# A change to a kernel

A Trainium2 kernel in Tile for eight cores. Each change is traced through the code before it is run; then its result is given, and at the end why.

## The inputs

From the reference program:

~~~python
D_MODEL = 1024
BATCH = 1
SEQ = 1024
DEPTH = 1
D_MIX = D_MODEL
D_RWKV = D_MIX // 2
D_S5 = D_MIX - D_RWKV
RWKV_HEAD = 64
N_RWKV_HEADS = D_RWKV // RWKV_HEAD
LORA_W = 64
LORA_A = 64
LORA_G = 128
S5_CH = 16
N_S5_GROUPS = D_S5 // S5_CH
S5_STATE = 64
D_FF = ((8 * D_MODEL // 3 + 255) // 256) * 256
D_SHIFT = 3 * D_RWKV + LORA_W + LORA_A + LORA_G
D_IN = D_SHIFT + D_S5
NORM_EPS = 1e-6
LNX_EPS = 64e-5
DT_MIN = 1e-3
DT_MAX = 1e-1
kernel_name = "hybrid_rwkv7_s5_adaln_block"
~~~

The reference program's inputs, by name, type and shape, before any split over the cores:

~~~text
x: bfloat16 [1, 1024, 1024]
c: bfloat16 [1, 1024]
w_ada: bfloat16 [1, 1024, 6144]
b_ada: bfloat16 [1, 6144]
w_in: bfloat16 [1, 1024, 2304]
mu_shift: bfloat16 [1, 1792]
rw_w0: bfloat16 [1, 512]
rw_w2: bfloat16 [1, 64, 512]
rw_a0: bfloat16 [1, 512]
rw_a2: bfloat16 [1, 64, 512]
rw_g2: bfloat16 [1, 128, 512]
rw_k_k: bfloat16 [1, 512]
rw_k_a: bfloat16 [1, 512]
rw_r_k: bfloat16 [1, 8, 64]
rw_lnx_w: bfloat16 [1, 512]
rw_lnx_b: bfloat16 [1, 512]
s5_a_re: bfloat16 [1, 32, 64]
s5_a_im: bfloat16 [1, 32, 64]
s5_log_dt: bfloat16 [1, 32]
s5_b_re: bfloat16 [1, 32, 64, 16]
s5_b_im: bfloat16 [1, 32, 64, 16]
s5_c_re: bfloat16 [1, 32, 16, 64]
s5_c_im: bfloat16 [1, 32, 16, 64]
s5_d: bfloat16 [1, 32, 16]
s5_w_glu: bfloat16 [1, 512, 512]
s5_b_glu: bfloat16 [1, 512]
s5_gain: bfloat16 [1, 512]
w_out: bfloat16 [1, 1024, 1024]
ffn_w_gate: bfloat16 [1, 1024, 2816]
ffn_w_up: bfloat16 [1, 1024, 2816]
ffn_w_down: bfloat16 [1, 2816, 1024]
final_gain: bfloat16 [1024]
~~~

## The kernel

This version passes the check below. Parts that the changes do not touch are left out, as marked.

~~~python
import math
from contextlib import ExitStack
import numpy as np
import concourse.bass as bass
import concourse.tile as tile
from concourse import mybir
from concourse.kernels.custom_comms.mesh import (
    tile_mesh_allgather_device,
    tile_mesh_alltoall_device,
)
F32, BF = mybir.dt.float32, mybir.dt.bfloat16
AF = mybir.ActivationFunctionType
OP = mybir.AluOpType
AX = mybir.AxisListType
C8 = ("core_a", "core_b", "hbm")
GROUPS = [list(range(8))]
C0 = 0.5 * math.exp(-0.5)
INV2PI = 1.0 / (2.0 * math.pi)
MAGIC = 12582912.0
D, T, FF, NF = 1024, 1024, 2816, 22
NI = 152
NCB, NCF = NI + 1920, 536
def tables(nc):
    p = np.arange(128)[:, None]
    s = p % 64
    q = np.arange(128)[None, :]
    t = np.arange(64)[None, :]
    cb = np.zeros((128, NCB), np.float32)
    cb[:, 0:128] = np.eye(128)
    cb[0:32, 128:132] = (p % 4 == np.arange(4))[0:32]
    cb[0:64, 132:140] = (p % 8 == np.arange(8))[0:64]
    cb[0:4, 140:144] = 0.125 * np.eye(4)
    cb[0:8, 144:152] = 0.125 * np.eye(8)
    c = cb[:, NI:]
    c[0:64, 1856:1920] = np.eye(64) - 1.0 / 64
    c[:, 0:64] = s == t
    for m in range(4):
        c[:, 64 + 64 * m:128 + 64 * m] = (t > s) if m % 2 == 0 else (t >= s)
    c[:, 320:384] = t < s
    blk = lambda j: (s >> j) == (t >> j)
    for j in range(6):
        c[:, 384 + 64 * j:448 + 64 * j] = blk(j + 1) & ~blk(j)
    for g in range(4):
        for k in range(16):
            c[64 + 16 * g + k, 768 + 240 * g + 112 + k] = 1.0
    for j in range(128):
        c[j % 16, 1728 + j] = 1.0
    cf = np.zeros((128, NCF), np.float32)
    same = (p // 64) == (q // 64)
    cf[:, 0:128] = -C0 * (same & (q >= p))
    cf[:, 128:256] = -C0 * (same & (q > p))
    cf[:, 256:384] = -C0 * (same & (q < p))
    cf[0:64, 384] = -C0
    cf[64:128, 385] = -C0
    cf[:, 386] = -C0 * (s[:, 0] + 1)
    cf[:, 387] = C0 * (s[:, 0] + 1)
    cf[:, 388] = -C0 * s[:, 0]
    cf[:, 389] = C0 * (s[:, 0] - 63)
    cf[:, 390] = -64 * C0
    cf[:, 391:400] = np.arange(9)
    cf[:, 400:408] = np.arange(7, -1, -1)
    cf[:, 408:536] = np.arange(1, 129)
    cb = np.ascontiguousarray(cb.astype(mybir.dt.np(BF)))
    return nc.inline_tensor(cb, name="const_bf"), nc.inline_tensor(cf, name="const_f32")
def input_shard_spec():
    v = (None, C8)
    return {
        "c": v, "w_ada": (None, C8, None),
        "rw_w0": v, "rw_a0": v, "rw_k_k": v, "rw_k_a": v, "rw_lnx_w": v, "rw_lnx_b": v,
        "rw_r_k": (None, C8, None),
        "rw_w2": (None, None, C8), "rw_a2": (None, None, C8), "rw_g2": (None, None, C8),
        "s5_a_re": (None, C8, None), "s5_a_im": (None, C8, None), "s5_log_dt": v,
        "s5_b_re": (None, C8, None, None), "s5_b_im": (None, C8, None, None),
        "s5_c_re": (None, C8, None, None), "s5_c_im": (None, C8, None, None),
        "s5_d": (None, C8, None),
    }
def kernel(tc, ins, outs):
    nc = tc.nc
    out = outs[0]
    V, A, G, PE, SP = nc.vector, nc.scalar, nc.gpsimd, nc.tensor, nc.sync
    es = ExitStack()
    with es:
        P = es.enter_context(tc.tile_pool(name="persist", bufs=1))
        M_es = es.enter_context(ExitStack())
        M = M_es.enter_context(tc.tile_pool(name="mid", bufs=1))
        pss = es.enter_context(tc.tile_pool(name="ps", bufs=2, space=bass.MemoryType.PSUM))
        def sm(name, shape, dt=F32, tag="sm"):
            return pss.tile(shape, dt, name=name, tag=tag, bufs=2 if tag == "sm" else 3)
        def pt(shape, dt, name):
            return P.tile(shape, dt, name=name)
        def mm(o, l, r, start=True, stop=True):
            return PE.matmul(o, lhsT=l, rhs=r, start=start, stop=stop, skip_group_check=True)
        def tt(e, o, a, b, op):
            return e.tensor_tensor(out=o, in0=a, in1=b, op=op)
        def stt(e, o, a, s, b, op0, op1, **kw):
            return e.scalar_tensor_tensor(out=o, in0=a, scalar=s, in1=b, op0=op0, op1=op1, **kw)
        def ts(e, o, a, s1, s2=None, op0=OP.mult, op1=None):
            if op1 is None:
                return e.tensor_scalar(out=o, in0=a, scalar1=s1, scalar2=None, op0=op0)
            return e.tensor_scalar(out=o, in0=a, scalar1=s1, scalar2=s2, op0=op0, op1=op1)
        def after(a, b):
            tc.add_manual_dep(a.ins, b.ins.name, mybir.DependencyInfo(
                mybir.DependencyClass.NoSync, mybir.DependencyReason.DATA), reason="order")
        pid = SP.partition_id()
        F_es = es.enter_context(ExitStack())
        F = F_es.enter_context(tc.tile_pool(name="ffnw", bufs=1, side="right"))
        FB = 9
        wgate = F.tile([128, 8, FB * 128], BF, name="wgate")
        wup = F.tile([128, 8, FB * 128], BF, name="wup")
        E_es = es.enter_context(ExitStack())
        E = E_es.enter_context(tc.tile_pool(name="early", bufs=1, side="right"))
        def mt(shape, dt, name):
            return M.tile(shape, dt, name=name)
        def et(shape, dt, name):
            return E.tile(shape, dt, name=name)
        c_bf = et([128, 1], BF, "c_bf")
        SP.dma_start(out=c_bf[:], in_=ins["c"][0, :].rearrange("(p o) -> p o", o=1))
        wada = E.tile([128, 6144], BF, name="wada")
        SP.dma_start(out=wada[:, 0:2048], in_=ins["w_ada"][0, :, 0:2048])
        bada1 = E.tile([4, 512], BF, name="bada1")
        A.dma_start(out=bada1[:], in_=ins["b_ada"][0, 0:2048].rearrange("(b f) -> b f", f=512))
        cb_d, cf_d = tables(nc)
        idt = pt([128, NI], BF, "idt")
        A.dma_start(out=idt[:], in_=cb_d[:, 0:NI])
        ident = idt[:, 0:128]
        sel4, sel8 = idt[0:32, 128:132], idt[0:64, 132:140]
        ei4, ei8 = idt[0:4, 140:144], idt[0:8, 144:152]
        xb = E.tile([128, 8, D], BF, name="xb", tag="xb")
        for i in range(4):
            SP.dma_start(out=xb[:, 2 * i:2 * i + 2, :],
                         in_=ins["x"][0, 256 * i:256 * i + 256, :].rearrange("(n p) d -> p n d", p=128))
        spar = mt([128, 3, 2], BF, "spar")
        for n, k in enumerate(["s5_a_re", "s5_a_im"]):
            G.dma_start(out=spar[:, n, :], in_=ins[k][0].rearrange("(q h) p -> (h p) q", h=2))
        for h in range(2):
            G.dma_start(out=spar[h * 64:(h + 1) * 64, 2, :],
                        in_=ins["s5_log_dt"][0:1, :].rearrange("o (q h) -> o h q", h=2)[:, h, :].to_broadcast([64, 2]))
        sb = mt([128, 2, 2, 16], BF, "sb")
        for n, k in enumerate(["s5_b_re", "s5_b_im"]):
            G.dma_start(out=sb[:, n], in_=ins[k][0].rearrange("(q h) p c -> (h p) q c", h=2))
        scn = mt([64, 2, 2, 64], BF, "scn")
        for n, k in enumerate(["s5_c_re", "s5_c_im"]):
            G.dma_start(out=scn[:, n], in_=ins[k][0].rearrange("g c p -> (g c) p").unsqueeze(1).to_broadcast([64, 2, 64]))
        sd = mt([16, 4], BF, "sd")
        A.dma_start(out=sd[:], in_=ins["s5_d"][0].rearrange("g c -> c g"))
        mu = et([128, 4], BF, "mu")
        V.memset(mu[:], 0.0)
        c4 = et([128, 16], BF, "c4")
        c8 = et([128, 64], BF, "c8")
        V.memset(c4[:], 0.0)
        V.memset(c8[:], 0.0)
        A.activation(c4[:, 0:16:5], c_bf[:].to_broadcast([128, 4]), AF.Silu)
        A.activation(c8[:, 0:64:9], c_bf[:].to_broadcast([128, 8]), AF.Silu)
        ada1 = E.tile([4, 512], BF, name="ada1")
        ada2 = E.tile([8, 512], BF, name="ada2")
        adaG1 = E.tile([32, 512], BF, name="adaG1")
        adaG2 = M.tile([64, 512], BF, name="adaG2")
        pa = sm("pa", [128, 512], F32, "rb")
        for b in range(4):
            mm(pa[0:4, :], c4[:, 4 * b:4 * b + 4], wada[:, b * 512:(b + 1) * 512], b == 0, False)
        mm(pa[0:4, :], ei4, bada1[:], False, True)
        with tc.high_priority():
            A.copy(out=ada1[:], in_=pa[0:4, :])
            A.copy(out=mu[0:1, 0:1], in_=ada1[0:1, 0:1])
        tile_mesh_allgather_device(tc, adaG1[:], ada1[:], "R p f -> S (R p) f", replica_groups=GROUPS)
        mus = ins["mu_shift"][0, :].rearrange("(p o) -> p o", o=1)
        SP.dma_start(out=mu[0:64, 0:1], in_=mus[bass.ds(pid * 64, 64), :])
        SP.dma_start(out=mu[64:128, 0:1], in_=mus[bass.ds(pid * 64 + 512, 64), :])
        SP.dma_start(out=mu[0:64, 1:2], in_=mus[bass.ds(pid * 64 + 1024, 64), :])
        SP.dma_start(out=mu[:, 2:4], in_=ins["mu_shift"][0, 1536:1792].rearrange("(n p) -> p n", p=128))
        win = E.tile([128, 8, 512], BF, name="win", tag="win")
        w_in = ins["w_in"][0].rearrange("(n p) c -> p n c", p=128)
        SP.dma_start(out=win[:, :, 256:512], in_=w_in[:, :, 1536:1792])
        for n in range(3):
            SP.dma_start(out=win[:, :, n * 64:(n + 1) * 64], in_=w_in[:, :, bass.ds(pid * 64 + n * 512, 64)])
        SP.dma_start(out=win[:, :, 192:256], in_=w_in[:, :, bass.ds(pid * 64 + 1792, 64)])
        cf_t = mt([128, NCF], F32, "cf_t")
        SP.dma_start(out=cf_t[:], in_=cf_d[:, :])
        cb_t = mt([128, NCB - NI], BF, "cb_t")
        SP.dma_start(out=cb_t[:], in_=cb_d[:, NI:NCB])
        SP.dma_start(out=wada[:, 2048:6144], in_=ins["w_ada"][0, :, 2048:6144])
        bada2 = E.tile([8, 512], BF, name="bada2")
        SP.dma_start(out=bada2[:], in_=ins["b_ada"][0, 2048:6144].rearrange("(b f) -> b f", f=512))
        w2a2 = mt([128, 128], BF, "w2a2")
        V.memset(w2a2[:], 0.0)
        SP.dma_start(out=w2a2[0:64, 0:64], in_=ins["rw_w2"][0])
        SP.dma_start(out=w2a2[64:128, 64:128], in_=ins["rw_a2"][0])
        w0a0 = mt([1, 128], BF, "w0a0")
        SP.dma_start(out=w0a0[:, 0:64], in_=ins["rw_w0"][:, :])
        SP.dma_start(out=w0a0[:, 64:128], in_=ins["rw_a0"][:, :])
        g2 = mt([128, 64], BF, "g2")
        SP.dma_start(out=g2[:], in_=ins["rw_g2"][0])
        vec5 = mt([128, 5, 64], BF, "vec5")
        for n, k in enumerate(["rw_k_k", "rw_k_a", "rw_lnx_w", "rw_lnx_b"]):
            SP.dma_start(out=vec5[:, n, :], in_=ins[k][0:1, :].to_broadcast([128, 64]))
        SP.dma_start(out=vec5[:, 4, :], in_=ins["rw_r_k"][0].to_broadcast([128, 64]))
        KK, KA, LNW, LNB, RK = (vec5[:, n:n + 1, :] for n in range(5))
        KAn = mt([128, 1, 64], BF, "KAn")
        ones1 = pt([1, 128], BF, "ones1")
# ... lines 200 to 208 left out
        cen = cb_t[:, 1856:1920]
        tris = [cf_t[:, k * 128:(k + 1) * 128] for k in range(3)]
        chind = cf_t[:, 384:386]
        bias = cf_t[:, 386:391]
        t17 = cf_t[:, 391:408]
        tk = cf_t[:, 408:536]
        hT = E.tile([128, 8, T], BF, name="hT")
        ss = et([128, 8], F32, "ss")
        rs = et([128, 8], F32, "rs")
        sq = E.tile([128, D], BF, name="sq")
        sq2 = E.tile([128, D], BF, name="sq2")
        for i in range(8):
            if i % 2 == 0:
                A.activation(sq[:], xb[:, i, :], AF.Square, accum_out=ss[:, i:i + 1])
            else:
                last_sq = stt(V, sq2[:], xb[:, i, :], 1.0, xb[:, i, :], OP.mult, OP.mult, accum_out=ss[:, i:i + 1])
                sl = slice(i - 1, i + 1)
                ts(G, rs[:, sl], ss[:, sl], 1.0 / D, 1e-6, OP.mult, OP.add)
                tt(G, rs[:, sl], rs[:, sl], nhalf[:, sl], OP.pow)
                for i2 in (i - 1, i):
                    xn = E.tile([128, D], BF, name="xn", tag="xn", bufs=2)
                    last_xn = ts(V, xn[:], xb[:, i2, :], rs[:, i2:i2 + 1])
                    px = sm("px", [128, 8, 128], BF, "ra")
                    for d in range(8):
                        last_px = PE.transpose(px[:, d, :], xn[:, d * 128:(d + 1) * 128], ident)
                    e_ = hT[:, :, i2 * 128:(i2 + 1) * 128]
                    if i2 % 2 == 0:
                        A.copy(out=e_, in_=px[:])
                    else:
                        V.tensor_copy(out=e_, in_=px[:])
        sp32 = mt([128, 3, 2], F32, "sp32")
        after(V.tensor_copy(out=sp32[:], in_=spar[:]), last_sq)
        are, aim = sp32[:, 0, :], sp32[:, 1, :]
        dt_ = et([128, 2], F32, "dt_")
# ... lines 243 to 246 left out
        stt(V, cyc[:], dt_[:], INV2PI, aim, OP.mult, OP.mult)
        def frac(e, o, i, add, tmp):
            ts(e, o, i, add, None, OP.add)
            ts(e, tmp, o, MAGIC, -MAGIC, OP.add, OP.add)
            tt(e, o, o, tmp, OP.subtract)
# ... lines 252 to 276 left out
        pw9 = mt([128, 2, 2, 17], F32, "pw9")
        A.activation(pw9[:], ph9[:], AF.Sin, scale=2 * math.pi)
        A.activation(rot[:], rot[:], AF.Sin, scale=2 * math.pi)
        for r in range(2):
            tt(V, pw9[:, r], pw9[:, r], mag[:], OP.mult)
        V.tensor_copy(out=r8[:].unsqueeze(2), in_=mag[:, :, 8:9])
        pm = sm("pm", [128, 16], F32, "rb")
        for k in range(4):
            mm(pm[:, k:16:4], adaG1[:, k * 128:(k + 1) * 128], sel4)
        modm = et([128, 8], F32, "modm")
        shb = et([128, 8], BF, "shb")
        A.copy(out=shb[:], in_=pm[:, 0:8])
        ts(V, modm[:], pm[:, 8:16], 1.0, None, OP.add)
        wins = E.tile([128, 8, 512], BF, name="wins")
        for d in range(8):
            if d % 4 == 3:
                A.activation(wins[:, d, :], win[:, d, :], AF.Identity, scale=modm[:, d:d + 1])
            else:
                ts(V, wins[:, d, :], win[:, d, :], modm[:, d:d + 1])
        mu32 = et([128, 2, 4], F32, "mu32")
        after(V.tensor_copy(out=mu32[:, 0, :], in_=mu[:]), last_xn)
        after(ts(V, KAn[:], KA, -1.0), last_xn)
        ts(V, mu32[:, 1, :], mu[:], -1.0, 1.0, OP.mult, OP.add)
        pzb = sm("pzb", [128, 4], F32, "rb")
        for n in range(4):
            for d in range(8):
                mm(pzb[:, n:n + 1], win[:, d, n * 128:(n + 1) * 128], shb[:, d:d + 1], d == 0, d == 7)
        zbias = et([128, 2, 4], F32, "zbias")
        V.tensor_copy(out=zbias[:, 0, :], in_=pzb[:])
        tt(V, zbias[:, 1, :], zbias[:, 0, :], mu32[:, 0, :], OP.mult)
        zza = pt([128, 4, 128], BF, "zza")
        ya = pt([128, 4, 128], BF, "ya")
        zt = {n: mt([128, T], BF, "z%d" % n) for n in range(4)}
        zl = et([128, 4], F32, "zl")
        def project(h, order):
            for n in order:
                pz = sm("pz", [128, 512], F32, "ra" if h == 0 else "rb")
                c_ = slice(h * 512, (h + 1) * 512)
                t1 = E.tile([128, 512], F32, name="t1", tag="t1", bufs=2)
                for d in range(8):
                    mm(pz[:], wins[:, d, n * 128:(n + 1) * 128], hT[:, d, c_], d == 0, d == 7)
                A.activation(t1[:], pz[:], AF.Identity, scale=mu32[:, 1, n:n + 1], bias=zbias[:, 0, n:n + 1])
                if h == 0:
                    tt(V, zt[n][:, 0:1], t1[:, 0:1], zbias[:, 1, n:n + 1], OP.subtract)
                    V.tensor_copy(out=zl[:, n:n + 1], in_=pz[:, 511:512])
                else:
                    stt(V, zt[n][:, 512:513], zl[:, n:n + 1], mu32[:, 0, n:n + 1], t1[:, 0:1], OP.mult, OP.add)
                stt(V, zt[n][:, h * 512 + 1:h * 512 + 512], pz[:, 0:511], mu32[:, 0, n:n + 1], t1[:, 1:512], OP.mult, OP.add)
        zA, zB, zC, zD = zt[0], zt[1], zt[2], zt[3]
        project(0, [1])
        project(1, [1])
        project(0, [2, 0, 3])
        pa2 = sm("pa2", [128, 512], F32, "rb")
        for b in range(8):
            mm(pa2[0:8, :], c8[:, 8 * b:8 * b + 8], wada[:, (b + 4) * 512:(b + 5) * 512], b == 0, False)
        mm(pa2[0:8, :], ei8, bada2[:], False, True)
        A.copy(out=ada2[:], in_=pa2[0:8, :])
        tile_mesh_allgather_device(tc, adaG2[:], ada2[:], "R p f -> S (R p) f", replica_groups=GROUPS)
        TA = mt([128, 4, 8, 64], BF, "TA")
        BH = mt([128, 8, 64], BF, "BH")
        KH = mt([128, 8, 64], BF, "KH")
        rkv = mt([128, 8, 192], BF, "rkv")
        vc = mt([128, 8, 64], BF, "vc")
        DC = mt([128, 16], F32, "DC")
        LG = mt([128, 8, 64], BF, "LG")
        BG = mt([128, 8, 64], F32, "BG")
        ys = pt([64, T], BF, "ys")
        first = [True]
        def wt(hf, shape, dt, name):
            return (M if hf == 0 and first[0] else M2).tile(shape, dt, name=name, tag=name + str(hf))
        def b64(a):
            return a.unsqueeze(2).to_broadcast([128, 4, 64])
        def rwkv(hf):
            i0 = hf * 4
            def rm(name, shape, dt=F32):
                return sm(name, shape, dt, "ra" if hf == 0 else "rb")
            c_ = slice(hf * 512, (hf + 1) * 512)
# ... lines 354 to 448 left out
            LM = wt(hf, [128, 4, 64], BF, "LM")
# ... lines 450 to 464 left out
            CH = [(i, c) for i in range(4) for c in range(2)]
# ... lines 466 to 471 left out
            Q = wt(hf, [128, 4, 64], BF, "Q")
# ... lines 473 to 479 left out
            for j in range(1, 6):
                yield
                O = wt(hf, [128, 4, 64], BF, "O%d" % j)
# ... lines 483 to 500 left out
                Q = Qn
# ... lines 502 to 535 left out
            for i, c in CH:
# ... lines 537 to 539 left out
                stp = M2.tile([128, 64], F32, name="stp", tag="stp%d" % hf, bufs=2)
# ... lines 541 to 562 left out
        ha, hb = rwkv(0), rwkv(1)
# ... lines 564 to 569 left out
        V.reciprocal(out=cf[:, 0], in_=cf[:, 0])
# ... lines 571 to 590 left out
        V.tensor_copy(out=bbh[:], in_=bb[:])
# ... lines 592 to 595 left out
        cc = et([128, 2, 2, 16], F32, "cc")
# ... lines 597 to 636 left out
        V.tensor_copy(out=pbT[:], in_=pp[:].rearrange("p (r q) f -> p r q f", r=2))
        mg = mt([128, 4, 128], BF, "mg")
        G.memset(mg[:], 0.0)
        sd32 = et([16, 4], F32, "sd32")
        V.tensor_copy(out=sd32[:], in_=sd[:])
        kb = et([16, 4, 128], BF, "kb")
        pks = [sm("pkA", [16, 2, 128]), sm("pkB", [16, 2, 128])]
        for g in range(4):
            q, h = g // 2, g % 2
            hs = slice(h * 64, (h + 1) * 64)
            for r in range(2):
                mm(pks[h][:, q, :], bbh[hs, r, q, :], capad[hs, q, r, 0:8, :].rearrange("p a c -> p (a c)"), r == 0, r == 1)
        for h in range(2):
            A.copy(out=kb[:, h:4:2, :], in_=pks[h][:])
            for q in range(2):
                g = 2 * q + h
                stt(V, kb[:, g, 0:16], ident[0:16, 0:16], sd32[:, g:g + 1], pks[h][:, q, 0:16], OP.mult, OP.add)
        for j in range(8):
            last_mg = SP.dma_start(out=mg[j * 16:(j + 1) * 16, :, j * 16:128], in_=kb[:, :, 0:128 - j * 16])
        s5w = E.tile([128, 4096], F32, name="s5w", tag="xb")
        s5b = E.tile([128, 4096], BF, name="s5b", tag="win")
        ug = s5b[:, 0:512].rearrange("p (g k) -> p g k", g=4)
        pu = sm("pu", [128, 4, 128])
        uv = zB[64:128, :].rearrange("p (k j) -> p j k", j=8)
        for g in range(4):
            for j in range(8):
                mm(pu[:, g, :], sel[64:128, g, 112 - 16 * j:240 - 16 * j], uv[:, j, :], j == 0, j == 7)
        A.copy(out=ug, in_=pu[:])
        pw_ = sm("pw_", [128, 2, 2, 128])
        for g in range(4):
            q, h = g // 2, g % 2
            for r in range(2):
                mm(pw_[h * 64:(h + 1) * 64, r, q, :], pbT[:, r, q, h * 64:(h + 1) * 64], ug[:, g, :])
        sa = s5w[:, 0:1024].rearrange("p (a q k) -> p a q k", a=4, q=2)
        wv = s5w[:, 1024:1536].rearrange("p (a q k) -> p a q k", a=2, q=2)
        co, si = rot[:, 0], rot[:, 1]
# ... lines 673 to 677 left out
        tt(G, wv[:, 1], sa[:, 2], sa[:, 3], OP.subtract)
        sc_ = s5w[:, 1536:2048].rearrange("p (a q k) -> p a q k", a=2, q=2)
        for r in range(2):
            for q in range(2):
                V.tensor_tensor_scan(out=sc_[:, r, q, :], data0=r8[:, q:q + 1].to_broadcast([128, 128]),
                                     data1=wv[:, r, q, :], initial=0.0, op0=OP.mult, op1=OP.add)
        sst = s5b[:, 512:1028].rearrange("p (a q k) -> p a q k", a=2, q=2)
        G.memset(sst[:, :, :, 0:1], 0.0)
        tt(V, sa[:, 0], sc_[:, 0], co, OP.mult)
        tt(G, sa[:, 1], sc_[:, 1], si, OP.mult)
        tt(V, sa[:, 2], sc_[:, 1], co, OP.mult)
        tt(G, sa[:, 3], sc_[:, 0], si, OP.mult)
        tt(V, sst[:, 0, :, 1:129], sa[:, 0], sa[:, 1], OP.subtract)
        tt(V, sst[:, 1, :, 1:129], sa[:, 2], sa[:, 3], OP.add)
        pys = [sm("py0", [128, 2, 128]), sm("py1", [128, 2, 128])]
        for g in range(4):
            q, h = g // 2, g % 2
            hs = slice(h * 64, (h + 1) * 64)
            mm(pys[h][:, q, :], ug[:, g, :], mg[:, g, :], True, False)
            for r in range(2):
                mm(pys[h][:, q, :], sst[hs, r, q, 0:128], capad[hs, q, r, 1:9, :].rearrange("p a c -> p (a c)"), False, r == 1)
        zz = s5b[:, 1028:1540].rearrange("p (j c) -> p j c", j=8)
        yb = s5w[:, 2048:2560].rearrange("p (a q k) -> p a q k", a=2, q=2)
        for h in range(2):
            A.copy(out=yb[:, h], in_=pys[h][:])
        gl = sa[:, 0:2]
        tt(G, gl, yb, yb, OP.mult)
        ts(G, gl, gl, 0.044715, 1.0, OP.mult, OP.add)
        tt(G, gl, gl, yb, OP.mult)
        A.activation(gl, gl, AF.Tanh, scale=math.sqrt(2.0 / math.pi))
        ts(G, gl, gl, 0.5, 0.5, OP.mult, OP.add)
        for h in range(2):
            tt(G, zz.rearrange("p j (q h c) -> p h q j c", q=2, h=2)[:, h], gl[:, h].rearrange("p q (j c) -> p q j c", j=8),
               yb[:, h].rearrange("p q (j c) -> p q j c", j=8), OP.mult)
        pzz = sm("pzz", [64, 8, 128], BF)
        for j in range(8):
            PE.transpose(pzz[:, j, :], zz[:, j, :], ident)
        zzs = s5b[0:64, 1540:2564]
        A.copy(out=zzs.rearrange("p (k j) -> p j k", j=8), in_=pzz)
        tile_mesh_alltoall_device(tc, zza[:], zzs.rearrange("p (s f) -> p s f", s=8), "R (Q P) S F -> S (R P) Q F", sizes={"Q": 4},
                                  replica_groups=GROUPS)
        project(1, [2, 0, 3])
        wglu = pt([128, 4, 512], BF, "wglu")
        wo1 = pt([128, 4, D], BF, "wo1")
        for b in range(8):
            SP.dma_start(out=wglu[b * 16:(b + 1) * 16], in_=ins["s5_w_glu"][0, b * 64:(b + 1) * 64, :].rearrange("(a p) c -> p a c", p=16))
            SP.dma_start(out=wo1[b * 16:(b + 1) * 16], in_=ins["w_out"][0, b * 64:(b + 1) * 64, :].rearrange("(a p) c -> p a c", p=16))
        wo2 = pt([128, 4, D], BF, "wo2")
        SP.dma_start(out=wo2[:], in_=ins["w_out"][0, 512:1024, :].rearrange("(n p) c -> p n c", p=128))
        bglu = pt([1, 512], BF, "bglu")
        SP.dma_start(out=bglu[:], in_=ins["s5_b_glu"][:, :])
        gain = pt([128, 512], BF, "gain")
        SP.dma_start(out=gain[:], in_=ins["s5_gain"][0:1, :].to_broadcast([128, 512]))
        fgain = pt([128, D], BF, "fgain")
        SP.dma_start(out=fgain[:], in_=ins["final_gain"].rearrange("(o d) -> o d", o=1).to_broadcast([128, D]))
        xres = pt([128, D], BF, "xres")
        SP.dma_start(out=xres[:], in_=ins["x"][0, bass.ds(pid * 128, 128), :])
        E_es.close()
        gsrc = ins["ffn_w_gate"][0].rearrange("(n p) c -> p n c", p=128)
        usrc = ins["ffn_w_up"][0].rearrange("(n p) c -> p n c", p=128)
        for f in range(3):
            c_ = slice(f * 384, f * 384 + 384)
            after(SP.dma_start(out=wgate[:, :, c_], in_=gsrc[:, :, c_]), last_mg)
            after(SP.dma_start(out=wup[:, :, c_], in_=usrc[:, :, c_]), last_mg)
        M2 = M_es.enter_context(tc.tile_pool(name="mid2", bufs=1, reuse_waits="tile"))
        def m2t(shape, dt, name):
            return M2.tile(shape, dt, name=name)
        CT = m2t([128, 4, 4, 128], BF, "CT")
        AM = m2t([128, 8, 4, 64], BF, "AM")
        AkV = m2t([128, 8, 64], BF, "AkV")
        WZ = m2t([128, 8, 128], BF, "WZ")
        Hs = m2t([64, 16, 128], BF, "Hs")
        Gs = m2t([128, 16, 64], BF, "Gs")
        RH = m2t([128, 8, 64], BF, "RH")
        S = m2t([128, 17, 64], BF, "S")
        V.memset(S[:, 0, :], 0.0)
        yo = m2t([128, 8, 64], BF, "yo")
        modf = pt([128, 2, 8], F32, "modf")
        pm2 = sm("pm2", [128, 16])
        for k in range(4):
            mm(pm2[:, k:16:4], adaG2[:, k * 128:(k + 1) * 128], sel8[:, 2:6])
        A.copy(out=modf[:, 0, :], in_=pm2[:, 0:8])
        ts(V, modf[:, 1, :], pm2[:, 8:16], 1.0, None, OP.add)
        gm = pt([128, 2, D], BF, "gm")
        for n in range(2):
            for h in range(2):
                pg_ = sm("pg_", [128, 512])
                b = 6 * n + h
                mm(pg_[:], sel8[:, b:b + 1].to_broadcast([64, 128]), adaG2[:])
                A.copy(out=gm[:, n, h * 512:(h + 1) * 512], in_=pg_[:])
        next(hb)
        next(ha)
        next(hb)
        for _ in range(2):
            next(ha)
            next(hb)
        for _ in range(4):
            next(ha)
            next(hb)
        pzt = sm("pzt", [128, 512], BF)
        pzv = pzt[:].rearrange("t (r a p) -> t a r p", r=8, a=4)
        for a in range(4):
            PE.transpose(pzv[:, a], zza[:, a, :], ident)
        ztm = m2t([128, 512], BF, "ztm")
        V.tensor_copy(out=ztm[:], in_=pzt[:])
        pgl = sm("pgl", [128, 512])
        mm(pgl[:], ones1[:], bglu[:], True, False)
        for r in range(4):
            mm(pgl[:], zza[:, r, :], wglu[:, r, :], False, r == 3)
        sg = m2t([128, 512], F32, "sg")
        A.activation(sg[:], pgl[:], AF.Tanh, scale=0.5)
        stt(V, sg[:], sg[:], 1.0, ztm[:], OP.add, OP.mult)
        s5s = m2t([128, 4], F32, "s5s")
        sj = m2t([128, 512], BF, "sj")
        A.activation(sj[:], sg[:], AF.Square, scale=0.5, accum_out=s5s[:, 0:1])
        ts(G, s5s[:, 1:2], s5s[:, 0:1], 1.0 / 512, 1e-6, OP.mult, OP.add)
        tt(G, s5s[:, 2:3], s5s[:, 1:2], nhalf[:, 0:1], OP.pow)
        ts(G, s5s[:, 3:4], s5s[:, 2:3], 0.5)
        so = m2t([128, 512], BF, "so")
        stt(V, so[:], sg[:], s5s[:, 3:4], gain[:], OP.mult, OP.mult)
        pst = sm("pst", [128, 4, 128], BF)
        for r in range(4):
            PE.transpose(pst[:, r, :], so[:, r * 128:(r + 1) * 128], ident)
        sT = m2t([128, 4, 128], BF, "sT")
        V.tensor_copy(out=sT[:], in_=pst[:])
        pmx = [sm("pmx0", [128, 512]), sm("pmx1", [128, 512])]
        for h in range(2):
            c_ = slice(h * 512, (h + 1) * 512)
            for r in range(4):
                mm(pmx[h][:], sT[:, r, :], wo2[:, r, c_], r == 0, False)
        next(ha)
        next(hb)
        next(ha)
        for _ in ha:
            pass
        for _ in hb:
            pass
        tile_mesh_alltoall_device(tc, ya[:], ys[:].rearrange("p (s f) -> p s f", s=8), "R (Q P) S F -> S (R P) Q F", sizes={"Q": 4},
                                  replica_groups=GROUPS)
        M_es.close()
        L = es.enter_context(tc.tile_pool(name="late", bufs=1, reuse_waits="tile"))
        lt = lambda shape, dt, name: L.tile(shape, dt, name=name, tag=name)
        wg2 = L.tile([128, 8, (NF - FB) * 128], BF, name="wg2")
        wu2 = L.tile([128, 8, (NF - FB) * 128], BF, name="wu2")
        for t_ in (wg2, wu2):
            A.copy(out=t_[0:1, 0, 0:1], in_=ys[0:1, T - 1:T])
        for lo, hi in ((FB, 13), (13, 18), (18, NF)):
            sl = slice((lo - FB) * 128, (hi - FB) * 128)
            SP.dma_start(out=wg2[:, :, sl], in_=gsrc[:, :, lo * 128:hi * 128])
            SP.dma_start(out=wu2[:, :, sl], in_=usrc[:, :, lo * 128:hi * 128])
        wdn = L.tile([128, NF, D], BF, name="wdn")
# ... lines 829 to 839 left out
        xn2 = lt([128, D], BF, "xn2")
        def rms(o, a):
            tt(G, st2[:, o:o + 1], st2[:, a:a + 1], st2[:, a + 1:a + 2], OP.add)
            ts(G, st2[:, o:o + 1], st2[:, o:o + 1], 1.0 / D, 1e-6, OP.mult, OP.add)
            tt(G, st2[:, o:o + 1], st2[:, o:o + 1], nhalf[:, 0:1], OP.pow)
# ... lines 845 to 862 left out
        for f in range(6):
# ... lines 864 to 866 left out
            for k in range(nf):
                wg_, fo = (wgate, f * 4 + k) if f * 4 + k < FB else (wg2, f * 4 + k - FB)
                fc = slice(fo * 128, (fo + 1) * 128)
                for d in range(8):
                    mm(pgt[:, k, :], wg_[:, d, fc], h2[:, d, :], d == 0, d == 7)
            for k in range(nf):
                wu_, fo = (wup, f * 4 + k) if f * 4 + k < FB else (wu2, f * 4 + k - FB)
                fc = slice(fo * 128, (fo + 1) * 128)
                for d in range(8):
                    mm(pup[:, k, :], wu_[:, d, fc], h2[:, d, :], d == 0, d == 7)
            sl_ = L.tile([128, 4, 128], F32, name="sl_", tag="sl_", bufs=2)
            A.activation(sl_[:, 0:nf], pgt[:, 0:nf], AF.Silu)
            tt(V, ac[:, f * 4:f * 4 + nf, :], sl_[:, 0:nf], pup[:, 0:nf], OP.mult)
        F_es.close()
        X = es.enter_context(tc.tile_pool(name="xo", bufs=1, side="right", reuse_waits="tile"))
        x3 = X.tile([128, D], F32, name="x3")
        xg = X.tile([128, D], F32, name="xg")
        st3 = X.tile([128, 8], F32, name="st3")
        xo = X.tile([128, D], BF, name="xo")
        for qd in range(4):
            c_ = slice(qd * 256, (qd + 1) * 256)
            pdn = sm("pdn", [128, 256], F32, ("ra", "rb")[qd % 2])
            for f in range(NF):
                mm(pdn[:], ac[:, f, :], wdn[:, f, c_], f == 0, f == NF - 1)
            tt(V, x3[:, c_], pdn[:], gm[:, 1, c_], OP.mult)
            tt(V, x3[:, c_], x3[:, c_], x2[:, c_], OP.add)
            A.activation(junk[:, c_], x3[:, c_], AF.Square, accum_out=st3[:, qd:qd + 1])
            tt(G, xg[:, c_], x3[:, c_], fgain[:, c_], OP.mult)
        V.tensor_reduce(out=st3[:, 4:5], in_=st3[:, 0:4], axis=AX.X, op=OP.add)
        ts(G, st3[:, 5:6], st3[:, 4:5], 1.0 / D, 1e-6, OP.mult, OP.add)
        tt(G, st3[:, 6:7], st3[:, 5:6], nhalf[:, 0:1], OP.pow)
        ts(V, xo[:, 0:640], xg[:, 0:640], st3[:, 6:7])
        A.activation(xo[:, 640:1024], xg[:, 640:1024], AF.Identity, scale=st3[:, 6:7])
        xall = X.tile([128, 8, D], BF, name="xall")
        tile_mesh_allgather_device(tc, xall[:], xo[:], "R p f -> S p R f", replica_groups=GROUPS)
        SP.dma_start(out=out[0].rearrange("(r p) d -> p r d", p=128), in_=xall[:])
~~~

## The check

Each version is built for the chip and then run in the instruction-level simulator with its race detector on. The run must end, and the outputs must be finite and agree with the reference within bounds. A version can fail by a data race, a semaphore race, a deadlock, NaN or inf, wrong values, a read of memory that it has not written, or a refusal by the build. The simulator fills memory that was never written with NaN and refuses most reads of bytes that still belong to an earlier tile. Tile gives a tile its slot at its first write; tiles of one tag take their slots in the order in which the code first writes them, while other ready work may be reordered; a deadlock over slots is found when the kernel is built.

## Change 1, to the kernel above

~~~diff
--- before.py
+++ after.py
@@ -4,6 +4,7 @@
 import concourse.bass as bass
 import concourse.tile as tile
 from concourse import mybir
+from concourse.libnrt import PhysicalAddress, get_dma_mask_from_physical, logical_to_physical_core_id
 from concourse.kernels.custom_comms.mesh import (
     tile_mesh_allgather_device,
     tile_mesh_alltoall_device,
@@ -113,11 +114,23 @@
             return M.tile(shape, dt, name=name)
         def et(shape, dt, name):
             return E.tile(shape, dt, name=name)
+        wada = E.tile([128, 6144], BF, name="wada")
+        ada1 = E.tile([4, 512], BF, name="ada1")
+        ada2 = E.tile([8, 512], BF, name="ada2")
+        adaG1 = E.tile([32, 512], BF, name="adaG1")
+        bada1 = E.tile([4, 512], BF, name="bada1")
+        bada2 = E.tile([8, 512], BF, name="bada2")
+        sq = E.tile([128, D], BF, name="sq")
+        sq2 = E.tile([128, D], BF, name="sq2")
+        xns = [E.tile([128, D], BF, name="xn%d" % i) for i in range(2)]
+        hT = E.tile([128, 8, T], BF, name="hT")
+        wins = E.tile([128, 8, 512], BF, name="wins")
+        t1s = [E.tile([128, 512], F32, name="t1%d" % i) for i in range(2)]
+        xb = E.tile([128, 8, D], BF, name="xb")
+        win = E.tile([128, 8, 512], BF, name="win")
         c_bf = et([128, 1], BF, "c_bf")
         SP.dma_start(out=c_bf[:], in_=ins["c"][0, :].rearrange("(p o) -> p o", o=1))
-        wada = E.tile([128, 6144], BF, name="wada")
         SP.dma_start(out=wada[:, 0:2048], in_=ins["w_ada"][0, :, 0:2048])
-        bada1 = E.tile([4, 512], BF, name="bada1")
         A.dma_start(out=bada1[:], in_=ins["b_ada"][0, 0:2048].rearrange("(b f) -> b f", f=512))
         cb_d, cf_d = tables(nc)
         idt = pt([128, NI], BF, "idt")
@@ -125,7 +138,6 @@
         ident = idt[:, 0:128]
         sel4, sel8 = idt[0:32, 128:132], idt[0:64, 132:140]
         ei4, ei8 = idt[0:4, 140:144], idt[0:8, 144:152]
-        xb = E.tile([128, 8, D], BF, name="xb", tag="xb")
         for i in range(4):
             SP.dma_start(out=xb[:, 2 * i:2 * i + 2, :],
                          in_=ins["x"][0, 256 * i:256 * i + 256, :].rearrange("(n p) d -> p n d", p=128))
@@ -151,9 +163,6 @@
         V.memset(c8[:], 0.0)
         A.activation(c4[:, 0:16:5], c_bf[:].to_broadcast([128, 4]), AF.Silu)
         A.activation(c8[:, 0:64:9], c_bf[:].to_broadcast([128, 8]), AF.Silu)
-        ada1 = E.tile([4, 512], BF, name="ada1")
-        ada2 = E.tile([8, 512], BF, name="ada2")
-        adaG1 = E.tile([32, 512], BF, name="adaG1")
         adaG2 = M.tile([64, 512], BF, name="adaG2")
         pa = sm("pa", [128, 512], F32, "rb")
         for b in range(4):
@@ -168,7 +177,6 @@
         SP.dma_start(out=mu[64:128, 0:1], in_=mus[bass.ds(pid * 64 + 512, 64), :])
         SP.dma_start(out=mu[0:64, 1:2], in_=mus[bass.ds(pid * 64 + 1024, 64), :])
         SP.dma_start(out=mu[:, 2:4], in_=ins["mu_shift"][0, 1536:1792].rearrange("(n p) -> p n", p=128))
-        win = E.tile([128, 8, 512], BF, name="win", tag="win")
         w_in = ins["w_in"][0].rearrange("(n p) c -> p n c", p=128)
         SP.dma_start(out=win[:, :, 256:512], in_=w_in[:, :, 1536:1792])
         for n in range(3):
@@ -179,7 +187,6 @@
         cb_t = mt([128, NCB - NI], BF, "cb_t")
         SP.dma_start(out=cb_t[:], in_=cb_d[:, NI:NCB])
         SP.dma_start(out=wada[:, 2048:6144], in_=ins["w_ada"][0, :, 2048:6144])
-        bada2 = E.tile([8, 512], BF, name="bada2")
         SP.dma_start(out=bada2[:], in_=ins["b_ada"][0, 2048:6144].rearrange("(b f) -> b f", f=512))
         w2a2 = mt([128, 128], BF, "w2a2")
         V.memset(w2a2[:], 0.0)
@@ -212,11 +219,8 @@
         bias = cf_t[:, 386:391]
         t17 = cf_t[:, 391:408]
         tk = cf_t[:, 408:536]
-        hT = E.tile([128, 8, T], BF, name="hT")
         ss = et([128, 8], F32, "ss")
         rs = et([128, 8], F32, "rs")
-        sq = E.tile([128, D], BF, name="sq")
-        sq2 = E.tile([128, D], BF, name="sq2")
         for i in range(8):
             if i % 2 == 0:
                 A.activation(sq[:], xb[:, i, :], AF.Square, accum_out=ss[:, i:i + 1])
@@ -226,7 +230,7 @@
                 ts(G, rs[:, sl], ss[:, sl], 1.0 / D, 1e-6, OP.mult, OP.add)
                 tt(G, rs[:, sl], rs[:, sl], nhalf[:, sl], OP.pow)
                 for i2 in (i - 1, i):
-                    xn = E.tile([128, D], BF, name="xn", tag="xn", bufs=2)
+                    xn = xns[i2 % 2]
                     last_xn = ts(V, xn[:], xb[:, i2, :], rs[:, i2:i2 + 1])
                     px = sm("px", [128, 8, 128], BF, "ra")
                     for d in range(8):
@@ -287,7 +291,6 @@
         shb = et([128, 8], BF, "shb")
         A.copy(out=shb[:], in_=pm[:, 0:8])
         ts(V, modm[:], pm[:, 8:16], 1.0, None, OP.add)
-        wins = E.tile([128, 8, 512], BF, name="wins")
         for d in range(8):
             if d % 4 == 3:
                 A.activation(wins[:, d, :], win[:, d, :], AF.Identity, scale=modm[:, d:d + 1])
@@ -308,11 +311,13 @@
         ya = pt([128, 4, 128], BF, "ya")
         zt = {n: mt([128, T], BF, "z%d" % n) for n in range(4)}
         zl = et([128, 4], F32, "zl")
+        tn = [0]
         def project(h, order):
             for n in order:
                 pz = sm("pz", [128, 512], F32, "ra" if h == 0 else "rb")
                 c_ = slice(h * 512, (h + 1) * 512)
-                t1 = E.tile([128, 512], F32, name="t1", tag="t1", bufs=2)
+                t1 = t1s[tn[0] % 2]
+                tn[0] += 1
                 for d in range(8):
                     mm(pz[:], wins[:, d, n * 128:(n + 1) * 128], hT[:, d, c_], d == 0, d == 7)
                 A.activation(t1[:], pz[:], AF.Identity, scale=mu32[:, 1, n:n + 1], bias=zbias[:, 0, n:n + 1])
@@ -326,6 +331,17 @@
         project(0, [1])
         project(1, [1])
         project(0, [2, 0, 3])
+        wglu = pt([128, 4, 512], BF, "wglu")
+        wo1 = pt([128, 4, D], BF, "wo1")
+        for b in range(8):
+            SP.dma_start(out=wglu[b * 16:(b + 1) * 16], in_=ins["s5_w_glu"][0, b * 64:(b + 1) * 64, :].rearrange("(a p) c -> p a c", p=16))
+            SP.dma_start(out=wo1[b * 16:(b + 1) * 16], in_=ins["w_out"][0, b * 64:(b + 1) * 64, :].rearrange("(a p) c -> p a c", p=16))
+        gsrc = ins["ffn_w_gate"][0].rearrange("(n p) c -> p n c", p=128)
+        usrc = ins["ffn_w_up"][0].rearrange("(n p) c -> p n c", p=128)
+        for f in range(2):
+            c_ = slice(f * 384, f * 384 + 384)
+            SP.dma_start(out=wgate[:, :, c_], in_=gsrc[:, :, c_])
+            last_f = SP.dma_start(out=wup[:, :, c_], in_=usrc[:, :, c_])
         pa2 = sm("pa2", [128, 512], F32, "rb")
         for b in range(8):
             mm(pa2[0:8, :], c8[:, 8 * b:8 * b + 8], wada[:, (b + 4) * 512:(b + 5) * 512], b == 0, False)
@@ -652,9 +668,41 @@
                 g = 2 * q + h
                 stt(V, kb[:, g, 0:16], ident[0:16, 0:16], sd32[:, g:g + 1], pks[h][:, q, 0:16], OP.mult, OP.add)
         for j in range(8):
-            last_mg = SP.dma_start(out=mg[j * 16:(j + 1) * 16, :, j * 16:128], in_=kb[:, :, 0:128 - j * 16])
-        s5w = E.tile([128, 4096], F32, name="s5w", tag="xb")
-        s5b = E.tile([128, 4096], BF, name="s5b", tag="win")
+            mgd = SP.dma_start(out=mg[j * 16:(j + 1) * 16, :, j * 16:128], in_=kb[:, :, 0:128 - j * 16])
+            if j == 0:
+                after(mgd, last_f)
+        project(1, [2, 0, 3])
+        wo2 = pt([128, 4, D], BF, "wo2")
+        SP.dma_start(out=wo2[:], in_=ins["w_out"][0, 512:1024, :].rearrange("(n p) c -> p n c", p=128))
+        bglu = pt([1, 512], BF, "bglu")
+        SP.dma_start(out=bglu[:], in_=ins["s5_b_glu"][:, :])
+        gain = pt([128, 512], BF, "gain")
+        SP.dma_start(out=gain[:], in_=ins["s5_gain"][0:1, :].to_broadcast([128, 512]))
+        fgain = pt([128, D], BF, "fgain")
+        SP.dma_start(out=fgain[:], in_=ins["final_gain"].rearrange("(o d) -> o d", o=1).to_broadcast([128, D]))
+        xres = pt([128, D], BF, "xres")
+        SP.dma_start(out=xres[:], in_=ins["x"][0, bass.ds(pid * 128, 128), :])
+        c_ = slice(768, 1152)
+        for t_, src in ((wgate, gsrc), (wup, usrc)):
+            SP.dma_start(out=t_[:, :, c_], in_=src[:, :, c_])
+        E_es.close()
+        M2 = M_es.enter_context(tc.tile_pool(name="mid2", bufs=1, reuse_waits="tile"))
+        def m2t(shape, dt, name):
+            return M2.tile(shape, dt, name=name)
+        CT = m2t([128, 4, 4, 128], BF, "CT")
+        AM = m2t([128, 8, 4, 64], BF, "AM")
+        AkV = m2t([128, 8, 64], BF, "AkV")
+        s5w = m2t([128, 2560], F32, "s5w")
+        s5b = m2t([128, 2564], BF, "s5b")
+        WZ = m2t([128, 8, 128], BF, "WZ")
+        Hs = m2t([64, 16, 128], BF, "Hs")
+        Gs = m2t([128, 16, 64], BF, "Gs")
+        RH = m2t([128, 8, 64], BF, "RH")
+        S = m2t([128, 17, 64], BF, "S")
+        V.memset(S[:, 0, :], 0.0)
+        yo = m2t([128, 8, 64], BF, "yo")
+        next(ha)
+        next(hb)
         ug = s5b[:, 0:512].rearrange("p (g k) -> p g k", g=4)
         pu = sm("pu", [128, 4, 128])
         uv = zB[64:128, :].rearrange("p (k j) -> p j k", j=8)
@@ -689,6 +737,11 @@
         tt(G, sa[:, 3], sc_[:, 0], si, OP.mult)
         tt(V, sst[:, 0, :, 1:129], sa[:, 0], sa[:, 1], OP.subtract)
         tt(V, sst[:, 1, :, 1:129], sa[:, 2], sa[:, 3], OP.add)
+        next(ha)
+        next(hb)
+        next(ha)
+        next(ha)
+        next(hb)
         pys = [sm("py0", [128, 2, 128]), sm("py1", [128, 2, 128])]
         for g in range(4):
             q, h = g // 2, g % 2
@@ -716,42 +769,14 @@
         A.copy(out=zzs.rearrange("p (k j) -> p j k", j=8), in_=pzz)
         tile_mesh_alltoall_device(tc, zza[:], zzs.rearrange("p (s f) -> p s f", s=8), "R (Q P) S F -> S (R P) Q F", sizes={"Q": 4},
                                   replica_groups=GROUPS)
-        project(1, [2, 0, 3])
-        wglu = pt([128, 4, 512], BF, "wglu")
-        wo1 = pt([128, 4, D], BF, "wo1")
-        for b in range(8):
-            SP.dma_start(out=wglu[b * 16:(b + 1) * 16], in_=ins["s5_w_glu"][0, b * 64:(b + 1) * 64, :].rearrange("(a p) c -> p a c", p=16))
-            SP.dma_start(out=wo1[b * 16:(b + 1) * 16], in_=ins["w_out"][0, b * 64:(b + 1) * 64, :].rearrange("(a p) c -> p a c", p=16))
-        wo2 = pt([128, 4, D], BF, "wo2")
-        SP.dma_start(out=wo2[:], in_=ins["w_out"][0, 512:1024, :].rearrange("(n p) c -> p n c", p=128))
-        bglu = pt([1, 512], BF, "bglu")
-        SP.dma_start(out=bglu[:], in_=ins["s5_b_glu"][:, :])
-        gain = pt([128, 512], BF, "gain")
-        SP.dma_start(out=gain[:], in_=ins["s5_gain"][0:1, :].to_broadcast([128, 512]))
-        fgain = pt([128, D], BF, "fgain")
-        SP.dma_start(out=fgain[:], in_=ins["final_gain"].rearrange("(o d) -> o d", o=1).to_broadcast([128, D]))
-        xres = pt([128, D], BF, "xres")
-        SP.dma_start(out=xres[:], in_=ins["x"][0, bass.ds(pid * 128, 128), :])
-        E_es.close()
-        gsrc = ins["ffn_w_gate"][0].rearrange("(n p) c -> p n c", p=128)
-        usrc = ins["ffn_w_up"][0].rearrange("(n p) c -> p n c", p=128)
-        for f in range(3):
-            c_ = slice(f * 384, f * 384 + 384)
-            after(SP.dma_start(out=wgate[:, :, c_], in_=gsrc[:, :, c_]), last_mg)
-            after(SP.dma_start(out=wup[:, :, c_], in_=usrc[:, :, c_]), last_mg)
-        M2 = M_es.enter_context(tc.tile_pool(name="mid2", bufs=1, reuse_waits="tile"))
-        def m2t(shape, dt, name):
-            return M2.tile(shape, dt, name=name)
-        CT = m2t([128, 4, 4, 128], BF, "CT")
-        AM = m2t([128, 8, 4, 64], BF, "AM")
-        AkV = m2t([128, 8, 64], BF, "AkV")
-        WZ = m2t([128, 8, 128], BF, "WZ")
-        Hs = m2t([64, 16, 128], BF, "Hs")
-        Gs = m2t([128, 16, 64], BF, "Gs")
-        RH = m2t([128, 8, 64], BF, "RH")
-        S = m2t([128, 17, 64], BF, "S")
-        V.memset(S[:, 0, :], 0.0)
-        yo = m2t([128, 8, 64], BF, "yo")
+        next(ha)
+        next(hb)
+        next(ha)
+        next(hb)
+        next(ha)
+        next(hb)
+        next(ha)
+        next(hb)
         modf = pt([128, 2, 8], F32, "modf")
         pm2 = sm("pm2", [128, 16])
         for k in range(4):
@@ -767,13 +792,6 @@
                 A.copy(out=gm[:, n, h * 512:(h + 1) * 512], in_=pg_[:])
         next(hb)
         next(ha)
-        next(hb)
-        for _ in range(2):
-            next(ha)
-            next(hb)
-        for _ in range(4):
-            next(ha)
-            next(hb)
         pzt = sm("pzt", [128, 512], BF)
         pzv = pzt[:].rearrange("t (r a p) -> t a r p", r=8, a=4)
         for a in range(4):
@@ -781,9 +799,11 @@
         ztm = m2t([128, 512], BF, "ztm")
         V.tensor_copy(out=ztm[:], in_=pzt[:])
         pgl = sm("pgl", [128, 512])
-        mm(pgl[:], ones1[:], bglu[:], True, False)
-        for r in range(4):
-            mm(pgl[:], zza[:, r, :], wglu[:, r, :], False, r == 3)
+        for h in range(2):
+            c_ = slice(h * 256, (h + 1) * 256)
+            mm(pgl[:, c_], ones1[:], bglu[:, c_], True, False)
+            for r in range(4):
+                mm(pgl[:, c_], zza[:, r, :], wglu[:, r, c_], False, r == 3)
         sg = m2t([128, 512], F32, "sg")
         A.activation(sg[:], pgl[:], AF.Tanh, scale=0.5)
         stt(V, sg[:], sg[:], 1.0, ztm[:], OP.add, OP.mult)
@@ -802,12 +822,12 @@
         V.tensor_copy(out=sT[:], in_=pst[:])
         pmx = [sm("pmx0", [128, 512]), sm("pmx1", [128, 512])]
         for h in range(2):
-            c_ = slice(h * 512, (h + 1) * 512)
-            for r in range(4):
-                mm(pmx[h][:], sT[:, r, :], wo2[:, r, c_], r == 0, False)
-        next(ha)
+            mm(pmx[h][:], sT[:, 0, :], wo2[:, 0, h * 512:(h + 1) * 512], True, False)
+            for r in range(1, 4):
+                for h2_ in range(2):
+                    c_ = slice(h * 512 + h2_ * 256, h * 512 + h2_ * 256 + 256)
+                    mm(pmx[h][:, h2_ * 256:h2_ * 256 + 256], sT[:, r, :], wo2[:, r, c_], False, False)
         next(hb)
-        next(ha)
         for _ in ha:
             pass
         for _ in hb:
@@ -879,6 +899,10 @@
             tt(V, ac[:, f * 4:f * 4 + nf, :], sl_[:, 0:nf], pup[:, 0:nf], OP.mult)
         F_es.close()
         X = es.enter_context(tc.tile_pool(name="xo", bufs=1, side="right", reuse_waits="tile"))
+        NP = 4
+        xq = [X.tile([128, 8, D // NP], BF, name="xq%d" % i) for i in range(NP)]
+        for i in range(NP):
+            (V if i % 2 else G).memset(xq[i][:], 0.0)
         x3 = X.tile([128, D], F32, name="x3")
         xg = X.tile([128, D], F32, name="xg")
         st3 = X.tile([128, 8], F32, name="st3")
@@ -895,8 +919,25 @@
         V.tensor_reduce(out=st3[:, 4:5], in_=st3[:, 0:4], axis=AX.X, op=OP.add)
         ts(G, st3[:, 5:6], st3[:, 4:5], 1.0 / D, 1e-6, OP.mult, OP.add)
         tt(G, st3[:, 6:7], st3[:, 5:6], nhalf[:, 0:1], OP.pow)
-        ts(V, xo[:, 0:640], xg[:, 0:640], st3[:, 6:7])
-        A.activation(xo[:, 640:1024], xg[:, 640:1024], AF.Identity, scale=st3[:, 6:7])
-        xall = X.tile([128, 8, D], BF, name="xall")
-        tile_mesh_allgather_device(tc, xall[:], xo[:], "R p f -> S p R f", replica_groups=GROUPS)
-        SP.dma_start(out=out[0].rearrange("(r p) d -> p r d", p=128), in_=xall[:])
+        for i in range(NP):
+            c_ = slice(i * (D // NP), (i + 1) * (D // NP))
+            if i % 2 == 0:
+                ts(V, xo[:, c_], xg[:, c_], st3[:, 6:7])
+            else:
+                A.activation(xo[:, c_], xg[:, c_], AF.Identity, scale=st3[:, 6:7])
+        phys = lambda arm, r: logical_to_physical_core_id(arm.logical - arm.logical % 8 + r, arm.node_id_4)
+        ocol = out[0].rearrange("(r p) d -> p r d", p=128)
+        with tc.collective(replica_groups=GROUPS, shared_outs=[x_[:] for x_ in xq], sems=NP) as cc:
+            for arm in tc.SwitchCoreId([mybir.EngineType.Pool]):
+                me = arm.logical % 8
+                dst = phys(arm, 0)
+                pa_ = PhysicalAddress.from_phys(dst, node_id=arm.node_id_4)
+                for i in range(NP):
+                    cc.remote_dma(xq[i][:, me, :], xo[:, i * (D // NP):(i + 1) * (D // NP)], remote_sem=cc.sems[i],
+                                  pid=pa_.pnc, routing_id=pa_.rid, dma_engine_mask=get_dma_mask_from_physical(arm.pa.phys, dst))
+            for i in range(NP):
+                for arm in tc.SwitchCoreId([mybir.EngineType.Pool]):
+                    if arm.logical % 8 == 0:
+                        cc.wait_inc(cc.sems[i], sum(get_dma_mask_from_physical(phys(arm, r), phys(arm, 0)).bit_count()
+                                                    for r in range(8)), acquire=[xq[i][:]])
+                SP.dma_start(out=ocol[:, :, i * (D // NP):(i + 1) * (D // NP)], in_=xq[i][:])
~~~

### Trace

1. The diff, hunk by hunk.
   - Import of three core-address helpers.
   - `wada` through `win` are declared at the head of `E`. `xns` and `t1s` become pairs of named tiles in place of tags with `bufs=2`. `xb` and `win` lose their explicit tags.
   - `wglu`, `wo1` and two thirds of `wgate`/`wup` load after `project(0, [2, 0, 3])`; `last_f` is the last of those loads.
   - The first `mg` DMA is ordered after `last_f`. `project(1, [2, 0, 3])` and the remaining loads come before `E_es.close()`.
   - `M2` opens earlier. `s5w`, `s5b` move from `E` to `M2`, as [128, 2560] F32 and [128, 2564] BF.
   - `next(ha)`/`next(hb)` are interleaved with the S5 tail.
   - `pgl` and `pmx` are split by columns within a bank.
   - The closing all-gather becomes four remote gathers into core 0, with `xq[0..3]` and `cc.sems[0..3]`.

2. Can the fixed pairs lose rotation? `xn = xns[i2 % 2]`: i2 = 0 takes tile 0, 1 takes 1, 2 takes 0 again, 7 takes 1. The write at i2 = 2 follows the transposes of i2 = 0 as a write after read, which Tile tracks from tile accesses. For `t1s`, `tn` runs 0 to 7: four projections at h = 0 and four at h = 1 over the three kinds of call. Its writer is `A.activation(t1[:], ...)` over all 512 columns and its readers follow in the same trip. Every byte read is freshly written.

3. Does `after(mgd, last_f)` make a cycle? Its first argument is the later instruction, as in `after(V.tensor_copy(out=sp32...), last_sq)`. `last_f` reads DRAM and writes `wup`, which has no reader yet, so it never waits on `mg`. The columns are 0:384 and 384:768, then 768:1152 = 9*128, so every gate column below `FB` is loaded.

4. Are the narrower `s5w`, `s5b` large enough? `s5w`: `sa` 0:1024, `wv` to 1536, `sc_` to 2048, `yb` to 2560, exactly the width. `s5b`: `ug` 0:512, `sst` 512:1028 (4*129 = 516), `zz` 1028:1540, `zzs` 1540:2564, exactly the width. In `sst` column 0 is set by `G.memset` and 1:129 by the two `tt` calls, so the read `0:128` finds only written data. The two tiles cost 10240 + 5128 bytes, while the closed `E` returns far more (`xb` and `hT` alone are 32768).

5. What is read after `E_es.close()`? `sel` lies in an unseen line; `ident` is in `P`; `mg`, `pw9`, `cf_t`, `cb_t` and `zt` are in `M`. `capad`, `pbT`, `rot` and `r8` are made in lines left out, so their pool cannot be read. `hT`, `wins`, `mu32`, `zbias` and `zl` serve `project`, whose last call is before the close. `sd32`, `kb` and `cc` are `et` tiles; the first two are read only before it, and no printed line after it reads the tile `cc`. Nothing printed reads a dead tile.

6. Do the generators see what they need? Visible steps in the old code: `ha` 1+2+4+2 = 9, `hb` 2+2+4+1 = 9, then both drained. In the new code `ha` has 1, then 3, then 4, then 1 = 9; `hb` has 1, 2, 4, 1, 1 = 9. Then `for _ in ha` drains before `for _ in hb`, so the state that half 1 may take from half 0 keeps its place. The first visible `next(hb)` follows `project(1, [2, 0, 3])` and the creation of `CT` to `yo`. The generators' `rm` tiles use "ra" or "rb"; the S5 tail uses "sm". The bank count stays 3+3+2 = 8.

7. Could `pys` or `pmx` hold both "sm" slots across a request for a third? Between making `pys` and the copies to `yb` there is no `next`. `pmx` is held through `next(hb)` and the drains, as before, and `rm` there asks for "ra"/"rb". No slot cycle follows from printed lines.

8. Does the column split break accumulation? `pgl`: h = 0 runs five matmuls on 0:256, start True on the first. Then h = 1 starts True on 256:512. The Trainium skill's PSUM page says that such a start clears the bits of the whole 2 KiB bank but not data. The first half is complete by then and no later matmul adds to it, so its numbers survive. `pmx[h]`: r = 0 writes 0:512 with start True, setting all bits; r = 1, 2, 3 add to 0:256 and 256:512 with start False. Each column receives four products, and no second start clears a partial sum.

9. The gather: shapes. `xq[i]` is [128, 8, 256], `xo[:, i*256:(i+1)*256]` is [128, 256], and `xq[i][:, me, :]` matches. The four cover 1024 columns. `xo` is written by V for i = 0, 2 and by A for i = 1, 3. Row `me` lands at `ocol[:, me, :]`, the same row order as `"(r p) d -> p r d"` of the old output.

10. Can a remote write meet core 0's memset, or the old `wgate` bytes? The memset is traced before the collective, and `shared_outs=[x_[:] for x_ in xq]` names all four. A collective has ready signals that peers wait for, so the buffers are handed over first. The memset on G or V is a local write to SBUF, legal for both engines.

11. Do counts agree? Sender r uses `get_dma_mask_from_physical(arm.pa.phys, dst)` with dst = core 0 of its group. The waiter sums the `bit_count()` of that mask over r = 0..7, self included. Slice 0 uses `sems[0]`, slice 3 `sems[3]`: one semaphore per slice, so an early finish of slice 1 cannot fill slice 0's count. The Trainium skill's DMA page warns of exactly that for a shared semaphore. It does not say what a masked remote DMA adds per engine; one per set bit is what the code assumes on both sides.

12. Is the store ordered after the wait? On core 0 `cc.wait_inc(..., acquire=[xq[i][:]])` names the buffer that `SP.dma_start(out=ocol...)` then reads, so a tracked dependence from Pool to SP exists. Pool waits for slice 0, then 1, then 3 last; the senders do not depend on those waits, so no cycle arises.

13. What do cores 1 to 7 output? `dst = phys(arm, 0)` for every arm, and the wait is under `if arm.logical % 8 == 0`. There `xq` keeps its zeros, so those cores store zeros into their `out`. The bytes are written and finite. If every core's copy is compared, this is wrong values; if core 0's whole result is taken, it is right. No printed line states which. The explicit memset has no use on core 0, whose eight rows are all overwritten, so it exists to make the other cores' stores defined. That points to a design in which core 0's copy is the result.

14. Weighing. The local changes close: slots, bits, widths and generator counts agree. Two doubts remain: the zeros on cores 1 to 7 (wrong values) and the unseen pools of `capad`, `pbT`, `rot`, `r8` (a dead-tile read). Neither is established by a printed line. The riskiest new access is the store of `xq[i]` on core 0, closed by `acquire=[xq[i][:]]` with the summed mask count. The forecast is that the version passes.

Verdict before the run: it passes the check (chance of passing: 66 in 100).

### Result

The version passed the check.

## Why change 1 passed

A near version read memory that it had not written, or went out of bounds:

~~~text
concourse.bass_interp.WorkerFailure: Worker process crashed during simulation: 3 (exit code 1), 8 (exit code 1)
Worker 3 raised RuntimeError: Attempt to read data for sbuf tensor xall_2412 (id: 242) accessed memory that's potentially conflicting with
- wup_109 (line 110, id: 7)
(The other workers' errors are in this exception's `raised`, and on stderr.)
~~~

From that version to this one (the hunks that bear on the fault; one other is left out):

~~~diff
--- before.py
+++ after.py
@@ -899,4 +900,8 @@
         F_es.close()
         X = es.enter_context(tc.tile_pool(name="xo", bufs=1, side="right", reuse_waits="tile"))
+        NP = 4
+        xq = [X.tile([128, 8, D // NP], BF, name="xq%d" % i) for i in range(NP)]
+        for i in range(NP):
+            (V if i % 2 else G).memset(xq[i][:], 0.0)
         x3 = X.tile([128, D], F32, name="x3")
         xg = X.tile([128, D], F32, name="xg")
@@ -915,18 +920,24 @@
         ts(G, st3[:, 5:6], st3[:, 4:5], 1.0 / D, 1e-6, OP.mult, OP.add)
         tt(G, st3[:, 6:7], st3[:, 5:6], nhalf[:, 0:1], OP.pow)
-        ts(V, xo[:, 0:640], xg[:, 0:640], st3[:, 6:7])
-        A.activation(xo[:, 640:1024], xg[:, 640:1024], AF.Identity, scale=st3[:, 6:7])
-        xall = X.tile([128, 8, D], BF, name="xall")
+        for i in range(NP):
+            c_ = slice(i * (D // NP), (i + 1) * (D // NP))
+            if i % 2 == 0:
+                ts(V, xo[:, c_], xg[:, c_], st3[:, 6:7])
+            else:
+                A.activation(xo[:, c_], xg[:, c_], AF.Identity, scale=st3[:, 6:7])
         phys = lambda arm, r: logical_to_physical_core_id(arm.logical - arm.logical % 8 + r, arm.node_id_4)
-        with tc.collective(replica_groups=GROUPS, shared_outs=[xall[:]], sems=1) as cc:
-            (recv,) = cc.sems
+        ocol = out[0].rearrange("(r p) d -> p r d", p=128)
+        with tc.collective(replica_groups=GROUPS, shared_outs=[x_[:] for x_ in xq], sems=NP) as cc:
             for arm in tc.SwitchCoreId([mybir.EngineType.Pool]):
                 me = arm.logical % 8
                 dst = phys(arm, 0)
                 pa_ = PhysicalAddress.from_phys(dst, node_id=arm.node_id_4)
-                cc.remote_dma(xall[:, me, :], xo[:], remote_sem=recv, pid=pa_.pnc, routing_id=pa_.rid,
-                              dma_engine_mask=get_dma_mask_from_physical(arm.pa.phys, dst))
-                if me == 0:
-                    cc.wait_inc(recv, sum(get_dma_mask_from_physical(phys(arm, r), dst).bit_count() for r in range(8)),
-                                acquire=[xall[:]])
-        SP.dma_start(out=out[0].rearrange("(r p) d -> p r d", p=128), in_=xall[:])
+                for i in range(NP):
+                    cc.remote_dma(xq[i][:, me, :], xo[:, i * (D // NP):(i + 1) * (D // NP)], remote_sem=cc.sems[i],
+                                  pid=pa_.pnc, routing_id=pa_.rid, dma_engine_mask=get_dma_mask_from_physical(arm.pa.phys, dst))
+            for i in range(NP):
+                for arm in tc.SwitchCoreId([mybir.EngineType.Pool]):
+                    if arm.logical % 8 == 0:
+                        cc.wait_inc(cc.sems[i], sum(get_dma_mask_from_physical(phys(arm, r), phys(arm, 0)).bit_count()
+                                                    for r in range(8)), acquire=[xq[i][:]])
+                SP.dma_start(out=ocol[:, :, i * (D // NP):(i + 1) * (D // NP)], in_=xq[i][:])
~~~

The easiest place to break is the final store. Every `cc.remote_dma` targets `dst = phys(arm, 0)`, so only core 0 receives rows, yet `SP.dma_start(out=ocol[...], in_=xq[i][:])` stands outside any core test and all eight cores read `xq`.

On cores 1 to 7 the only write to those tiles is `(V if i % 2 else G).memset(xq[i][:], 0.0)`. It gives each tile its slot and fills it. The four tiles are 128 by 8 by 256, so the eight rows of each are covered.

The near version had no such write for `xall`: cores other than 0 read it with nothing put there locally. Worker 3 was refused because the bytes were "potentially conflicting with" `wup_109`, the earlier right-side tile. The message names both tiles. It does not say which core worker 3 is, but two workers crashed and only one can be core 0.

The deciding rule comes from the check above and the message: most reads of bytes that still belong to an earlier tile are refused.

On core 0, `acquire=[xq[i][:]]` makes each store wait for its own slice's count. The call itself executes nothing; the later read waits. After the join the wait is for the largest total over the arms, with the others padded, so the zero-filled cores do not hang. What the near version would do on a chip was not run.

The trace in hindsight. The forecast was right. Step 13 decided it: the memset makes the stores of cores 1 to 7 defined, which is what the near run lacked.

Step 12 is false: "Pool waits for slice 0, then 1, then 3 last" and "a tracked dependence from Pool to SP". `cc.wait_inc` holds no engine by default; each SP store waits for its own count. Step 2's "three kinds of call" is four calls of `project`, still eight trips.

The pass settles both doubts of step 14 as far as the check goes: zeros on cores 1 to 7 do not fail the comparison, and no read through `capad`, `pbT`, `rot` or `r8` is refused. Steps 5 and 6 rested on left-out lines; step 10's handover and step 11's count per mask bit were assumed.

To carry over. When an all-gather becomes a gather into one core while every core still stores the receive tile, check which local instruction writes that tile on the cores that receive nothing.
